# Reworked start-up loads and normalisation, and shared the second layer's normalised input between the query and key/value modulations

A Trainium2 kernel in raw Bass, reviewed for correctness before it was run.

## The reference

~~~python
import jax, jax.numpy as jnp
from jax import lax
import numpy as np
D_MODEL = 2048
BATCH = 1
SEQ = 256
DEPTH = 2
N_A = DEPTH // 2
N_B = DEPTH - N_A
CONV_WIDTH = 31
N_HEADS = 16
QK_NOPE_DIM = 128
QK_ROPE_DIM = 64
V_HEAD_DIM = 128
KV_LORA_RANK = 512
Q_LORA_RANK = 512
ROPE_THETA = 10000.0
Q_BLOCK = 128
D_FF = 4 * D_MODEL
EPS = 1e-6
NEG = -1e30
kernel_name = "yoco_conformer_mla_hybrid"
def rms_norm(x, g):
    xf = x.astype(jnp.float32)
    y = xf * lax.rsqrt(jnp.mean(xf * xf, axis=-1, keepdims=True) + EPS)
    return (y * g.astype(jnp.float32)).astype(x.dtype)
def layer_norm(x, g, b):
    xf = x.astype(jnp.float32)
    mu = jnp.mean(xf, axis=-1, keepdims=True)
    var = jnp.mean(jnp.square(xf - mu), axis=-1, keepdims=True)
    y = (xf - mu) * lax.rsqrt(var + EPS)
    return (y * g.astype(jnp.float32) + b.astype(jnp.float32)).astype(x.dtype)
def adaln(c, w, b, n):
    m = jax.nn.silu(c) @ w + b
    return jnp.split(m, n, axis=-1)
def modulate(h, shift, scale):
    return h * (1.0 + scale[:, None, :]) + shift[:, None, :]
def rope_tables(positions, dtype):
    inv = 1.0 / (ROPE_THETA ** (jnp.arange(0, QK_ROPE_DIM, 2, dtype=jnp.float32) / QK_ROPE_DIM))
    ang = positions.astype(jnp.float32)[..., None] * inv
    return jnp.cos(ang).astype(dtype), jnp.sin(ang).astype(dtype)
def apply_rope(x, cos, sin):
    x1, x2 = jnp.split(x, 2, axis=-1)
    return jnp.concatenate([x1 * cos - x2 * sin, x2 * cos + x1 * sin], axis=-1)
def conformer_conv(h, w_in, b_in, dw, dw_b, ln_g, ln_b, w_out, b_out):
    u = jax.nn.glu(h @ w_in + b_in, axis=-1)
    u = lax.conv_general_dilated(
        u, dw[:, None, :], window_strides=(1,), padding=[(CONV_WIDTH - 1, 0)],
        dimension_numbers=("NWC", "WIO", "NWC"), feature_group_count=D_MODEL) + dw_b
    u = jax.nn.silu(layer_norm(u, ln_g, ln_b))
    return u @ w_out + b_out
def mla_attention(q_nope, q_rope, k_nope, k_rope, v):
    b, s, h, _ = q_nope.shape
    nblk = s // Q_BLOCK
    scale = (QK_NOPE_DIM + QK_ROPE_DIM) ** -0.5
    qn = q_nope.reshape(b, nblk, Q_BLOCK, h, QK_NOPE_DIM).transpose(1, 0, 2, 3, 4)
    qr = q_rope.reshape(b, nblk, Q_BLOCK, h, QK_ROPE_DIM).transpose(1, 0, 2, 3, 4)
    key_pos = jnp.arange(s)
    def one_block(args):
        i, qn_b, qr_b = args
        sc = (jnp.einsum("bqhd,bkhd->bhqk", qn_b, k_nope)
              + jnp.einsum("bqhd,bkd->bhqk", qr_b, k_rope)).astype(jnp.float32) * scale
        q_pos = i * Q_BLOCK + jnp.arange(Q_BLOCK)
        mask = key_pos[None, :] <= q_pos[:, None]
        sc = jnp.where(mask[None, None], sc, NEG)
        p = jax.nn.softmax(sc, axis=-1).astype(v.dtype)
        return jnp.einsum("bhqk,bkhd->bqhd", p, v)
    out = lax.map(one_block, (jnp.arange(nblk), qn, qr))
    return out.transpose(1, 0, 2, 3, 4).reshape(b, s, h * V_HEAD_DIM)
def setup_inputs(seed: int = 0) -> dict:
    key = jax.random.key(seed)
    ks = iter(jax.random.split(key, 64))
    D = D_MODEL
    def nrm(shape, scale):
        return jax.random.normal(next(ks), shape, jnp.float32) * scale
    def gain(shape):
        return 1.0 + nrm(shape, 0.02)
    x = jax.random.normal(next(ks), (BATCH, SEQ, D), jnp.float32)
    c = jax.random.normal(next(ks), (BATCH, D), jnp.float32)
    positions = (jnp.arange(SEQ, dtype=jnp.int32)[None, :]
                 + jax.random.randint(next(ks), (BATCH, 1), 0, 1024, dtype=jnp.int32))
    ada_s = 0.1 * D ** -0.5
    return {
        "x": x, "c": c, "positions": positions,
        "w_ada_mix": nrm((DEPTH, D, 3 * D), ada_s), "b_ada_mix": nrm((DEPTH, 3 * D), 0.01),
        "w_ada_mlp": nrm((DEPTH, D, 3 * D), ada_s), "b_ada_mlp": nrm((DEPTH, 3 * D), 0.01),
        "g_pre_mix": gain((DEPTH, D)), "g_post_mix": gain((DEPTH, D)),
        "g_pre_mlp": gain((DEPTH, D)), "g_post_mlp": gain((DEPTH, D)),
        "conv_w_in": nrm((N_A, D, 2 * D), D ** -0.5), "conv_b_in": nrm((N_A, 2 * D), 0.01),
        "conv_dw": nrm((N_A, CONV_WIDTH, D), CONV_WIDTH ** -0.5), "conv_dw_b": nrm((N_A, D), 0.01),
        "conv_ln_g": gain((N_A, D)), "conv_ln_b": nrm((N_A, D), 0.01),
        "conv_w_out": nrm((N_A, D, D), D ** -0.5), "conv_b_out": nrm((N_A, D), 0.01),
        "w_ada_kv": nrm((D, 2 * D), ada_s), "b_ada_kv": nrm((2 * D,), 0.01), "g_kv": gain((D,)),
        "w_dkv": nrm((D, KV_LORA_RANK), D ** -0.5), "g_ckv": gain((KV_LORA_RANK,)),
        "w_kr": nrm((D, QK_ROPE_DIM), D ** -0.5),
        "w_uk": nrm((KV_LORA_RANK, N_HEADS * QK_NOPE_DIM), KV_LORA_RANK ** -0.5),
        "w_uv": nrm((KV_LORA_RANK, N_HEADS * V_HEAD_DIM), KV_LORA_RANK ** -0.5),
        "w_dq": nrm((N_B, D, Q_LORA_RANK), D ** -0.5), "g_cq": gain((N_B, Q_LORA_RANK)),
        "w_uq": nrm((N_B, Q_LORA_RANK, N_HEADS * (QK_NOPE_DIM + QK_ROPE_DIM)), Q_LORA_RANK ** -0.5),
        "w_o": nrm((N_B, N_HEADS * V_HEAD_DIM, D), (N_HEADS * V_HEAD_DIM) ** -0.5),
        "mlp_w_up": nrm((DEPTH, D, D_FF), D ** -0.5),
        "mlp_w_down": nrm((DEPTH, D_FF, D), D_FF ** -0.5),
    }
def reference(x, c, positions,
              w_ada_mix, b_ada_mix, w_ada_mlp, b_ada_mlp,
              g_pre_mix, g_post_mix, g_pre_mlp, g_post_mlp,
              conv_w_in, conv_b_in, conv_dw, conv_dw_b, conv_ln_g, conv_ln_b, conv_w_out, conv_b_out,
              w_ada_kv, b_ada_kv, g_kv,
              w_dkv, g_ckv, w_kr, w_uk, w_uv,
              w_dq, g_cq, w_uq, w_o,
              mlp_w_up, mlp_w_down):
    b, s, _ = x.shape
    cos, sin = rope_tables(positions, x.dtype)
    h = x
    k_nope = k_rope = v = None
    for l in range(DEPTH):
        shift, scale, gate = adaln(c, w_ada_mix[l], b_ada_mix[l], 3)
        hn = modulate(rms_norm(h, g_pre_mix[l]), shift, scale)
        if l < N_A:
            y = conformer_conv(hn, conv_w_in[l], conv_b_in[l], conv_dw[l], conv_dw_b[l],
                               conv_ln_g[l], conv_ln_b[l], conv_w_out[l], conv_b_out[l])
        else:
            j = l - N_A
            if j == 0:
                kv_shift, kv_scale = adaln(c, w_ada_kv, b_ada_kv, 2)
                kvn = modulate(rms_norm(h, g_kv), kv_shift, kv_scale)
                c_kv = rms_norm(kvn @ w_dkv, g_ckv)
                k_nope = (c_kv @ w_uk).reshape(b, s, N_HEADS, QK_NOPE_DIM)
                v = (c_kv @ w_uv).reshape(b, s, N_HEADS, V_HEAD_DIM)
                k_rope = apply_rope(kvn @ w_kr, cos, sin)
            c_q = rms_norm(hn @ w_dq[j], g_cq[j])
            q = (c_q @ w_uq[j]).reshape(b, s, N_HEADS, QK_NOPE_DIM + QK_ROPE_DIM)
            q_nope = q[..., :QK_NOPE_DIM]
            q_rope = apply_rope(q[..., QK_NOPE_DIM:], cos[:, :, None, :], sin[:, :, None, :])
            y = mla_attention(q_nope, q_rope, k_nope, k_rope, v) @ w_o[j]
        h = h + gate[:, None, :] * rms_norm(y, g_post_mix[l])
        shift, scale, gate = adaln(c, w_ada_mlp[l], b_ada_mlp[l], 3)
        hn = modulate(rms_norm(h, g_pre_mlp[l]), shift, scale)
        y = jnp.square(jax.nn.relu(hn @ mlp_w_up[l])) @ mlp_w_down[l]
        h = h + gate[:, None, :] * rms_norm(y, g_post_mlp[l])
    return h
_drawn_inputs = setup_inputs
def setup_inputs(seed=0):
    import zlib
    import numpy as np
    out = dict(_drawn_inputs(seed))
    spreads = {}
    factors = {'b_ada_mix': 3.95,
     'b_ada_mlp': 4.01,
     'g_pre_mix': 8.0,
     'g_post_mix': 8.0,
     'g_pre_mlp': 8.0,
     'g_post_mlp': 8.0,
     'conv_b_in': 8.0,
     'conv_dw_b': 8.0,
     'conv_ln_g': 8.0,
     'conv_ln_b': 8.0,
     'conv_b_out': 8.0,
     'b_ada_kv': 8.0,
     'g_kv': 8.0,
     'g_ckv': 8.0,
     'g_cq': 8.0}
    for name, (base, spread) in spreads.items():
        noise = np.random.default_rng([zlib.crc32(name.encode()), seed]).standard_normal(out[name].shape)
        drawn = base * np.exp(spread * noise) if base else spread * noise
        out[name] = __import__('jax').numpy.asarray(drawn.astype(out[name].dtype))
    for name, factor in factors.items():
        out[name] = (out[name] * factor).astype(out[name].dtype)
    return out
~~~

## The kernel before

This version passed the check below.

Parts that the change does not touch are left out, as marked.

~~~python
from collections import namedtuple
from contextlib import ExitStack
import concourse.bass as bass
import numpy as np
from concourse import mybir
P = 128
D = 2048
T = 256
NT = D // P
WIDTH = 31
HEADS, NOPE, ROPE, VDIM, RANK = 16, 128, 64, 128, 512
RT = RANK // P
FF = 4 * D
CHUNKS = FF // D
THETA = 10000.0
EPS = 1e-6
SCALE = float(NOPE + ROPE) ** -0.5
NEG = -1e30
PIECE = 2048
GT = 4
GP = NT // 4
G_OUT, G_MLP0 = 0, 4
G_DQ = G_MLP0 + 2 * GT * CHUNKS
G_KR, G_DKV, G_WO = G_DQ + 1, G_DQ + 2, G_DQ + 3
G_MLP1 = G_WO + 4
N_IN, N_OUT, N_MLP0 = 0, 32, 48
N_DQ = N_MLP0 + 8 * GP * CHUNKS
N_KR = N_DQ + GP
N_DKV = N_KR + 1
N_PAIR = N_DKV + GP
N_WO = N_PAIR + HEADS
N_MLP1 = N_WO + 4 * GP
N_ALL = N_MLP1 + 8 * GP * CHUNKS
M_MIX0, M_MLP0, M_KV, M_MIX1, M_MLP1 = 0, 48, 96, 128, 176
M_ALL = 224
IN_GROUPS = 2 * NT // GT
START_GROUPS = 4
PE_TAPS = 14
A_START, A_CONV, A_UP, A_DOWN = 32, 4, 2, 3
A_IN, A_LN, A_OUT, A_M0 = 32, 64, 68, 80
A_OUT_GROUP = 3
A_DKV = A_M0 + GT * (CHUNKS * (A_UP + A_DOWN) + 1)
A_PAIR = A_DKV + 4
A_PER_PAIR, A_WO_GROUP = 3, 4
A_WO = A_PAIR + A_PER_PAIR * HEADS // 2
A_M1 = A_WO + 4 * A_WO_GROUP
C_BADA = 0
C_PREMIX, C_POSTMIX, C_PREMLP, C_POSTMLP = 224, 256, 288, 320
C_CONV = 352
CONV = GT + 2 * (WIDTH + 1)
C_LNG = C_CONV + IN_GROUPS * CONV
C_LNB, C_BOUT, C_GKV = C_LNG + 16, C_LNG + 32, C_LNG + 48
C_GCKV, C_GCQ = C_LNG + 64, C_LNG + 68
C_ALL = C_LNG + 72
K_INV, K_SIGN, K_IDENT, K_MASK = 0, 1, 2, 130
K_ALL = K_MASK + 3 * P
S_H0, S_MU, S_VAR, S_Y0, S_H1, S_Y1, S_H2, S_CQ, S_CKV, S_Y2, S_H3, S_Y3 = range(12)
SQUARES = [4, 0, 4, 4, 4, 4, 4, 1, 1, 4, 4, 4]
BATCHES = [4, 1, 4, 1, 4, 1, 4, 1, 1, 1, 4, 1]
PARTIALS = [0, 0, 0, 3, 0, 3, 0, 0, 0, 3, 0, 3]
# ... lines 61 to 77 left out
def trunk(nc, x_t, c, pos, cols_d, consts_d, w_stream, ada_stream, out_t):
    f32, f32r, i32 = mybir.dt.float32, mybir.dt.float32r, mybir.dt.int32
    ALU, ACT, AX = mybir.AluOpType, mybir.ActivationFunctionType, mybir.AxisListType
    ctx = ExitStack()
    with ctx:
        def sb(name, shape, dt=f32):
            return ctx.enter_context(nc.sbuf_tensor(name, shape, dt))
        def sem(name):
            return ctx.enter_context(nc.semaphore(name))
        h = sb("h", [P, NT, T])
        with (nc.sbuf_tensor("diag0", [P, 2, PE_TAPS, P], f32) as diag0, nc.sbuf_tensor("xn_end", [P, NT * T * 2 - 2 * PE_TAPS * P], f32),
              nc.sbuf_tensor("xf", [P, NT, T], f32) as xf, nc.sbuf_tensor("diag1", [P, 2, PE_TAPS, P], f32) as diag1):
# ... lines 90 to 120 left out
        ps = ctx.enter_context(nc.psum_tensor("ps", [P, 8, 512], f32))
# ... lines 122 to 153 left out
        taps = sem("taps")
        squares = sem("squares")
        partial = sem("partial")
        total = sem("total")
        root_ready = sem("root_ready")
        rstd_ready = sem("rstd_ready")
        y_scaled = sem("y_scaled")
        gates_ready = sem("gates_ready")
        start_normed = sem("start_normed")
        coef_ready = sem("coef_ready")
        centred = sem("centred")
        scaled = sem("scaled")
        silu_done = sem("silu_done")
        h_ready = sem("h_ready")
        xf_ready = sem("xf_ready")
        xhi = sem("xhi")
        x_ready = sem("x_ready")
        step_done = sem("step_done")
        trig = sem("trig")
        ang = sem("ang")
        kv_copied = sem("kv_copied")
        q_copied = sem("q_copied")
        q_ready = sem("q_ready")
        q_step = sem("q_step")
        scores = sem("scores")
        masked = sem("masked")
        maxed = sem("maxed")
        exps = sem("exps")
        sums_inverted = sem("sums_inverted")
        probs_ready = sem("probs_ready")
        turned = sem("turned")
# ... lines 185 to 195 left out
        LAST_OF = {G_MLP0: S_Y0, G_DQ: S_Y1, G_MLP1: S_Y2, G_MLP1 + 8 * CHUNKS: S_Y3}
# ... lines 197 to 204 left out
        TAP_BANKS = (4, 5, 7, 4, 5, 7, 0, 2)
        LOAD_LEAD = 4
# ... lines 207 to 245 left out
        def _(sp):
            def load_w(p):
                s, n = p.static % 4, p.static
                if not p.loops and n < 4:
                    sp.wait_ge(ada_used, n + 3)
                elif n - 4 < N_OUT:
                    sp.wait_ge(native_used, value(p, -3))
                else:
                    sp.wait_ge(lo_ready, value(p, -3 - N_OUT, 2))
                sp.dma_start(raw[:, s, :], w_stream[value(p)]).then_inc(w_loaded[s], 16)
            def load_a(a):
                s = a.static % 2
                sp.wait_ge(ada_used, value(a, -1))
                sp.dma_start(ada[:, s, :], ada_stream[value(a)]).then_inc(ada_loaded[s], 16)
            def load_start(a):
                if 2 <= a < 6:
                    sp.dma_start(raw[:, a - 2, :], ada_stream[a]).then_inc(w_loaded[a - 2], 16)
                else:
                    if a >= 6:
                        sp.wait_ge(ada_used, a - 5 if a < 8 else a - 1)
                    sp.dma_start(ada[:, a % 2, :], ada_stream[a]).then_inc(ada_loaded[a % 2], 16)
            sp.dma_start(cb[:, :], c.rearrange("(o n) -> o n", o=1).broadcast_to([P, D])).then_inc(c_loaded, 16)
            sp.dma_start(cols[:, :], cols_d).then_inc(small_loaded, 16)
            sp.dma_start(consts[:, :], consts_d).then_inc(small_loaded, 16)
            sp.dma_start(posi[:, :], pos.rearrange("(o n) -> o n", o=1).broadcast_to([P, T])).then_inc(small_loaded, 16)
            for q in range(5):
                for k in range(8):
                    if q < 4:
                        load_start(8 * q + k)
                        if q == 0 and k % 2:
                            sp.dma_start(h[:, 2 * k - 2:2 * k + 2, :], x_t[:, 2 * k - 2:2 * k + 2, :]).then_inc(h_loaded[k // 2], 16)
                    if q and k % 2:
                        load_w(fixed(4 * (q - 1) + k // 2))
            def group(kind, g, n, a, per, t, u, q):
                run_order(group_order(GP, per, LOAD_LEAD), n, a, load_w, load_a)
            for k in range(IN_GROUPS):
                order = [x for x in group_order(GP, A_CONV, 0) if x[0] == "a" or k < IN_GROUPS - START_GROUPS]
                run_order(order, fixed(N_IN + GP * (START_GROUPS + k)), fixed(A_IN + A_CONV * k), load_w, load_a)
            for k in range(LOAD_LEAD):
                load_w(fixed(N_OUT + k))
            for k in range(A_OUT - A_LN):
                load_a(fixed(A_LN + k))
            for k in range(4):
                group("out", None, fixed(N_OUT + GP * k), fixed(A_OUT + A_OUT_GROUP * k), A_OUT_GROUP, fixed(k), None, k)
            mlp(sp, group, G_MLP0, N_MLP0, A_M0, A_UP, A_DOWN, A_UP + 1, 0)
            run_order(group_order(GP, 0, LOAD_LEAD), fixed(N_DQ), None, load_w, load_a)
# ... lines 292 to 302 left out
            for q in range(4):
                sp.wait_ge(h_ready, 12 + q + 1)
                sp.dma_start(out_t[:, 4 * q:4 * q + 4, :], h[:, 4 * q:4 * q + 4, :]).then_inc(stored, 16)
            sp.wait_ge(stored, 64)
        @block.scalar
        def _(act):
            def split_hi(p):
                s, d = p.static % 4, p.static % 2
                act.wait_ge(w_loaded[s], value(turn(p, 4), 2, 16))
                for half in range(2):
                    at = slice(half * PIECE // 2, (half + 1) * PIECE // 2)
                    wait(act, split_used, value(p, -N_OUT, 2) - 3 + half)
                    act.activation(wsp[:, d, 0, at], raw[:, s, at], ACT.Copy).then_inc(hi_ready, 1)
            def halves(g, n, b, tiles=4, pieces=GP):
                act.wait_ge(split_used, value(n, pieces - N_OUT, 2))
                wait(act, summed, value(g))
                act.activation(s1[:, 0:tiles, :], ps[:, b:b + tiles, T:2 * T], ACT.Copy).then_inc(low_copied, 1)
            def quarter(buf, q):
                return buf[:, 4 * q:4 * q + 4, :]
            def square_y(k, q, g):
                act.wait_ge(evac_done, g + 1)
                wait(act, partial, before(PARTIALS, k) + q)
                act.activation(s3[:, :, :], quarter(y, q), ACT.Square).then_inc(squares, 1)
                act.wait_ge(squares, before(SQUARES, k) + q + 1)
                act.wait_ge(gates_ready, {S_Y0: 1, S_Y1: 2, S_Y2: 3, S_Y3: 4}[k])
                for t in range(4 * q, 4 * q + 4):
                    last = act.activation(y[:, t, :], y[:, t, :], ACT.Copy, scale=co_g[:, t:t + 1])
                last.then_inc(y_scaled, 1)
            def group(kind, g, n, a, per, t, u, q):
# ... lines 332 to 336 left out
                if kind == "up":
                    act.wait_ge(evac_done, value(g, 1))
                    act.activation(hid[:, bass.ds(value(t, 0, 4), 4), 0, :], s2[:, :, :], ACT.Copy).then_inc(hid_hi, 1)
                elif q is not None:
                    square_y(LAST_OF[g.static - q + 4], q, g.static)
            def square(k, q, src, ready, at):
                act.wait_ge(ready, at)
                wait(act, total, before(BATCHES, k) + q - 1)
                act.activation((s3, s0)[q % 2][:, :, :], src, ACT.Square).then_inc(squares, 1)
            def load_root_table():
# ... lines 347 to 351 left out
            def shifted(dst, cb_, i):
                for q in range(4):
                    act.wait_ge(xf_ready, i + q + 1)
                    for t in range(4 * q, 4 * q + 4):
                        last = act.activation(dst[:, t, 0, :], y[:, t, :], ACT.Identity, bias=cb_[:, t:t + 1])
                    last.then_inc(xhi, 1)
            act.wait_ge(c_loaded, 16)
            act.activation(cb[:, :], cb[:, :], ACT.Silu).then_inc(c_ready, 1)
            act.wait_ge(ang, 1)
            act.activation(table[64:128, :], rstd[64:128, :], ACT.Sin, scale=consts[64:128, K_SIGN:K_SIGN + 1]).then_inc(trig, 1)
            act.wait_ge(ang, 2)
            act.activation(table[0:64, :], root[0:64, :], ACT.Sin, scale=-1.0, bias=epsc[0:64, 1:2]).then_inc(trig, 1)
            for q in range(4):
                square(S_H0, q, quarter(h, q), h_loaded[q], 16)
            take_root(S_H0, D)
            def diagonals(g):
                wait(act, pe_taps, g - 1)
                for t in range(2):
                    for w in range(PE_TAPS):
                        c0 = C_CONV + CONV * g + GT + t * (WIDTH + 1) + w
                        made = act.activation(diag[g % 2][:, t, w, :], ident, ACT.Copy, scale=cols[:, c0:c0 + 1])
                made.then_inc(diag_ready, 1)
            def gate_half(g):
                wait(act, native_used, product_end(g))
                wait(act, u_ready, g - 1)
                for t in range(2):
                    c0 = C_CONV + CONV * g + 2 + t
# ... lines 379 to 391 left out
            act.wait_ge(total, before(BATCHES, S_MU + 1))
            act.wait_ge(rstd_ready, inverses(S_H0))
            load_root_table()
            act.activation(root[:, :], ps[:, sum_bank[S_MU], 0:T], ACT.Copy, scale=1.0 / D).then_inc(root_ready, 1)
            for q in range(4):
                square(S_VAR, q, quarter(y, q), centred, q + 1)
            take_root(S_VAR, D)
            for q in range(4):
# ... lines 400 to 404 left out
                act.wait_ge(silu_done, q + 1)
                act.activation(hid[:, 4 * q:4 * q + 4, 0, :], quarter(y, q), ACT.Copy).then_inc(xhi, 1)
            load_root_table()
            for k in range(4):
                group("out", fixed(G_OUT + k), fixed(N_OUT + GP * k), None, 0, None, None, k)
            def post_and_pre(ky, kh, r, outs):
                take_root(ky, D)
                if kh is None:
                    return
                for q in range(4):
                    square(kh, q, quarter(h, q), h_ready, 4 * r + q + 1)
                take_root(kh, D)
                for dst, cb_, i in outs:
                    shifted(dst, cb_, i)
            post_and_pre(S_Y0, S_H1, 0, [(xn, co_b, 0)])
            mlp(act, group, G_MLP0, N_MLP0, A_M0, A_UP, A_DOWN, A_UP + 1, 0)
            post_and_pre(S_Y1, S_H2, 1, [(hid, co_b2, 4)])
            split_hi(fixed(N_DQ + 2))
            split_hi(fixed(N_DQ + 3))
            shifted(xn, co_b, 8)
            split_hi(fixed(N_DQ + 4))
            split_hi(fixed(N_DQ + 5))
            halves(fixed(G_DQ), fixed(N_DQ), banks_of(G_DQ))
            def rank_square(k, i, at):
                act.wait_ge(evac_done, at)
                wait(act, total, before(BATCHES, k))
                act.activation(s3[:, :, :], quarter(y, 2 * i), ACT.Square).then_inc(squares, 1)
            def rank_high(i, dst):
                act.wait_ge(xf_ready, 12 + i + 1)
                act.activation(dst[:, :, 0, :], quarter(y, 2 * i), ACT.Copy).then_inc(xhi, 1)
            split_hi(fixed(N_KR + 2))
            rank_square(S_CQ, 0, G_DQ + 1)
            halves(fixed(G_KR), fixed(N_KR), banks_of(G_KR), 1, 1)
            split_hi(fixed(N_DKV + 2))
            take_root(S_CQ, RANK)
            rank_high(0, cq)
            for k in (3, 4, 5):
                split_hi(fixed(N_DKV + k))
            halves(fixed(G_DKV), fixed(N_DKV), banks_of(G_DKV))
            rank_square(S_CKV, 1, G_DKV + 1)
            take_root(S_CKV, RANK)
            rank_high(1, ckv)
            def evac_q(p):
                act.wait_ge(split_used, value(p, 0, 4) + 2 * (N_PAIR - N_OUT + 1))
                act.wait_ge(x_ready, 18)
                wait(act, scores, value(p))
                act.activation(qn, ps[:, 2, :].rearrange("p (j n) -> p j n", j=2), ACT.Copy).then_inc(q_copied, 1)
            def evac_kv(p):
                b = p.static % 2
                act.wait_ge(split_used, value(p, 1, 4) + 2 * (N_PAIR - N_OUT))
                wait(act, scores, value(p))
                act.activation(kn, ps[:, 0, :].rearrange("p (j n) -> p j n", j=2), ACT.Copy)
                wait(act, o_done, value(p, -1))
                act.activation(vv[:, b], ps[:, 1, :].rearrange("p (j n) -> p j n", j=2), ACT.Copy).then_inc(kv_copied, 1)
            def pair(p, n, more):
                split_hi(ahead(n, 3))
# ... lines 461 to 475 left out
                act.wait_ge(turned, value(p, 1))
                wait(act, o_done, value(p))
                act.activation(prt, ps[:, 6:8, 0:3 * P], ACT.Copy).then_inc(prt_ready, 1)
                if more:
                    split_hi(ahead(n, 4))
                    evac_kv(ahead(p, 1))
                act.wait_ge(o_done, value(p, 1))
                act.activation(hid[:, bass.ds(value(p, 0, 2), 2), 0, :], ps[:, 2, :].rearrange("p (j n) -> p j n", j=2), ACT.Copy).then_inc(o_hi, 1)
            evac_q(fixed(0))
            split_hi(fixed(N_PAIR + 2))
            evac_kv(fixed(0))
            looped(act, 3, lambda i: [pair(at_loop(k, (2, i)), at_loop(N_PAIR + 2 * k, (4, i)), True) for k in range(2)])
            pair(fixed(6), fixed(N_PAIR + 12), True)
            pair(fixed(7), fixed(N_PAIR + 14), False)
            load_root_table()
            for k in range(4):
                group("wo", fixed(G_WO + k), fixed(N_WO + GP * k), None, 0, None, None, k)
            post_and_pre(S_Y2, S_H3, 2, [(xn, co_b, 14)])
            mlp(act, group, G_MLP1, N_MLP1, A_M1, 1, 0, 1, 16)
            post_and_pre(S_Y3, None, 3, [])
        @block.vector
        def _(ve):
            steps = [0]
            def step(ins):
                steps[0] += 1
                ins.then_inc(step_done, 1)
            def settled():
                ve.wait_ge(step_done, steps[0])
            def split_lo(p):
                s, d = p.static % 4, p.static % 2
                for half in range(2):
                    at = slice(half * PIECE // 2, (half + 1) * PIECE // 2)
                    ve.wait_ge(hi_ready, value(p, -N_OUT, 2) + half + 1)
                    ve.tensor_tensor(wsp[:, d, 1, at], raw[:, s, at], wsp[:, d, 0, at].bitcast(f32), ALU.subtract).then_inc(lo_ready, 1)
            def mod_column(a):
                if not a.loops:
# ... lines 512 to 520 left out
            def reduce_ada(a):
                s = a.static % 2
                ve.wait_ge(ada_loaded[s], value(turn(ahead(a, -4), 2), 1, 16))
                ve.tensor_tensor_reduce(out=ada[:, s, :], in0=ada[:, s, :], in1=cb[:, :], scale=1.0, scalar=0.0,
                                        op0=ALU.mult, op1=ALU.add, accum_out=mod_column(a)).then_inc(ada_used, 1)
            def add_halves(g, b):
                ve.wait_ge(low_copied, value(g, 1))
                wait(ve, evac_done, value(g))
                ve.tensor_tensor(s0[:, :, :], ps[:, b:b + 4, 0:T], s1[:, :, :], ALU.add).then_inc(summed, 1)
                ve.wait_ge(summed, value(g, 1))
            def sum_quarter(k, q):
                ve.wait_ge(squares, before(SQUARES, k) + q + 1)
                ve.tensor_reduce(s2[:, q, :], s3[:, :, :].rearrange("p t n -> p n t"), AX.X, ALU.add).then_inc(partial, 1)
            def group(kind, g, n, a, per, t, u, q):
                order = group_order(GP, per)
# ... lines 536 to 546 left out
                if kind == "out":
                    bias = cols[:, C_BOUT + 4 * q:C_BOUT + 4 * q + 4].rearrange("p (t o) -> p t o", o=1).broadcast_to([P, 4, T])
                    ve.tensor_tensor(quarter(y, q), s0[:, :, :], bias, ALU.add).then_inc(evac_done, 1)
                elif kind == "wo":
                    ve.tensor_copy(quarter(y, q), s0[:, :, :]).then_inc(evac_done, 1)
                elif kind == "down":
                    ve.wait_ge(y_cleared, 1 if g.static < G_DQ else 2)
                    ve.tensor_tensor(y[:, at, :], y[:, at, :], s0[:, :, :], ALU.add).then_inc(evac_done, 1)
                if kind != "up":
                    run_order(late, n, a, split_lo, reduce_ada)
                    return
                done = value(u) + value(t)
                ve.scalar_tensor_tensor(s2[:, :, :], s0[:, :, :], 0.0, s0[:, :, :], ALU.max, ALU.mult).then_inc(evac_done, 1)
                ve.wait_ge(hid_hi, done + 1)
                ve.tensor_tensor(hid[:, at, 1, :], s2[:, :, :], hid[:, at, 0, :].bitcast(f32), ALU.subtract).then_inc(hid_ready, 1)
# ... lines 562 to 576 left out
            def gate_gain(k):
# ... lines 578 to 583 left out
                settled()
                ve.tensor_tensor(co_g[:, :], co_g[:, :], cols[:, gain:gain + NT], ALU.mult).then_inc(gates_ready, 1)
            def times_gain(ca, r):
                wait(ve, h_ready, 4 * r)
                for t in range(NT):
                    last = ve.tensor_scalar(y[:, t, :], h[:, t, :], ca[:, t:t + 1], None, ALU.mult)
                step(last)
            def modulated(k, dst, cb_, i):
                settled()
                def times(q):
                    ve.tensor_tensor(quarter(y, q), quarter(y, q), wide(rstd), ALU.mult).then_inc(xf_ready, 1)
                times(0)
                for q in range(4):
                    if q < 3:
                        times(q + 1)
                    ve.wait_ge(xhi, i + q + 1)
                    for t in range(4 * q, 4 * q + 4):
                        last = ve.scalar_tensor_tensor(dst[:, t, 1, :], y[:, t, :], cb_[:, t:t + 1], dst[:, t, 0, :].bitcast(f32),
                                                       ALU.add, ALU.subtract)
                    last.then_inc(x_ready, 1)
            def residual(k, r):
                invert(k)
# ... lines 606 to 609 left out
                for q in range(4):
# ... lines 611 to 613 left out
                    ve.wait_ge(step_done, at)
                    ve.tensor_tensor(quarter(h, q), quarter(h, q), quarter(y, q), ALU.add).then_inc(h_ready, 1)
            ve.memset(epsc[:, 0:1], EPS)
            ve.memset(epsc[:, 1:2], float(np.pi / 2))
# ... lines 618 to 635 left out
            below = float(np.nextafter(np.float32(np.pi), np.float32(0)))
            ve.tensor_scalar(rstd[:, :], rstd[:, :], below, -below, ALU.min, ALU.max).then_inc(ang, 1)
            ve.wait_ge(ang, 1)
            ve.scalar_tensor_tensor(root[:, :], rstd[:, :], -1.0, rstd[:, :], ALU.mult, ALU.max).then_inc(ang, 1)
            ve.wait_ge(c_ready, 1)
            for q in range(4):
                for a in range(8 * q, 8 * q + 8):
                    m = M_MIX0 + 4 * q + a % 4 + (NT if a % 8 >= 4 else 0)
                    if 2 <= a < 6:
                        buf = raw[:, a - 2, :]
                        ve.wait_ge(w_loaded[a - 2], 16)
                    else:
                        buf = ada[:, a % 2, :]
                        ve.wait_ge(ada_loaded[a % 2], 16 if a < 2 else 16 * ((a - 4) // 2 + 1))
                    ve.tensor_tensor_reduce(out=buf, in0=buf, in1=cb[:, :], scale=1.0, scalar=0.0,
                                            op0=ALU.mult, op1=ALU.add, accum_out=mod[:, m:m + 1]).then_inc(ada_used, 1)
                if q == 0:
                    invert(S_H0)
                    for k in range(4):
                        ve.tensor_tensor(quarter(y, k), quarter(h, k), wide(rstd), ALU.mult).then_inc(start_normed, 1)
                ve.wait_ge(ada_used, 8 * q + 8)
                at = slice(4 * q, 4 * q + 4)
                shift, scale = slice(M_MIX0 + 4 * q, M_MIX0 + 4 * q + 4), slice(M_MIX0 + NT + 4 * q, M_MIX0 + NT + 4 * q + 4)
                step(ve.tensor_tensor(co_b[:, at], mod[:, shift], cols[:, shift], ALU.add))
                step(ve.tensor_tensor(co_a[:, at], mod[:, scale], cols[:, scale], ALU.add))
                settled()
                ve.scalar_tensor_tensor(co_a[:, at], co_a[:, at], 1.0, cols[:, C_PREMIX + 4 * q:C_PREMIX + 4 * q + 4],
                                        ALU.add, ALU.mult).then_inc(coef_ready, 1)
            def accumulator(g):
                return (s2, s0)[g // 2 % 2][:, 2 * (g % 2):2 * (g % 2) + 2, :]
            OWN = 2 * (WIDTH - PE_TAPS)
            def gated(g):
                ve.wait_ge(sig_ready, g + 1)
                wait(ve, taps, OWN * (g - 3))
                wait(ve, pe_taps, g - 3)
                for t in range(2):
                    c0 = C_CONV + CONV * g + t
# ... lines 673 to 680 left out
            def add_taps(g):
# ... lines 682 to 687 left out
                for w in range(PE_TAPS, WIDTH):
# ... lines 689 to 691 left out
                    for t in range(2):
                        acc, u = accumulator(g)[:, t, :], ubuf[:, g % 4, t, w:w + T]
                        c0 = C_CONV + CONV * g + GT + t * (WIDTH + 1)
                        if w == PE_TAPS:
                            ve.tensor_scalar(acc, u, cols[:, c0 + w:c0 + w + 1], cols[:, c0 + WIDTH:c0 + WIDTH + 1],
                                             ALU.mult, ALU.add).then_inc(taps, 1)
                            continue
                        ve.wait_ge(taps, OWN * g + 2 * (w - PE_TAPS - 1) + t + 1)
                        ve.scalar_tensor_tensor(acc, u, cols[:, c0 + w:c0 + w + 1], acc, ALU.mult, ALU.add).then_inc(taps, 1)
            for kind, g in ("g0", "g1", "g2", "g3", "t0", "g4", "t1", "t2", "t3", "g5", "t4", "g6", "t5", "g7", "t6", "t7"):
                (gated if kind == "g" else add_taps)(int(g))
# ... lines 703 to 707 left out
            ve.wait_ge(conv_done, IN_GROUPS)
            ve.wait_ge(root_ready, S_MU + 1)
            for q in range(4):
                ve.tensor_tensor(quarter(y, q), quarter(y, q), wide(root), ALU.subtract).then_inc(centred, 1)
            reduce_ada(fixed(A_LN + 1))
            reduce_ada(fixed(A_LN + 2))
            invert(S_VAR)
            for q in range(4):
                ve.tensor_tensor(quarter(y, q), quarter(y, q), wide(rstd), ALU.mult).then_inc(scaled, 1)
            for q in range(4):
                ve.wait_ge(xhi, q + 1)
                ve.tensor_tensor(hid[:, 4 * q:4 * q + 4, 1, :], quarter(y, q), hid[:, 4 * q:4 * q + 4, 0, :].bitcast(f32),
                                 ALU.subtract).then_inc(x_ready, 1)
            reduce_ada(fixed(A_LN + 3))
            for k in range(4):
                group("out", fixed(G_OUT + k), fixed(N_OUT + GP * k), fixed(A_OUT + A_OUT_GROUP * k), A_OUT_GROUP, fixed(k), None, k)
            ve.wait_ge(evac_done, G_MLP0)
            ve.wait_ge(ada_used, A_M0)
            scale_shift(co_a, co_b, M_MLP0, C_PREMLP)
            residual(S_Y0, 0)
            times_gain(co_a, 1)
            invert(S_H1)
            modulated(S_H1, xn, co_b, 4)
            ve.wait_ge(x_ready, 8)
            mlp(ve, group, G_MLP0, N_MLP0, A_M0, A_UP, A_DOWN, A_UP + 1, 0)
            ve.wait_ge(evac_done, G_DQ)
            ve.wait_ge(ada_used, A_DKV)
            scale_shift(co_a2, co_b2, M_MIX1, C_PREMIX + NT)
            scale_shift(co_a, co_b, M_KV, C_GKV)
            residual(S_Y1, 1)
            times_gain(co_a2, 2)
            invert(S_H2)
            modulated(S_H2, hid, co_b2, 8)
            split_lo(fixed(N_DQ + 2))
            ve.wait_ge(x_ready, 12)
            times_gain(co_a, 2)
            split_lo(fixed(N_DQ + 3))
            modulated(S_H2, xn, co_b, 12)
            split_lo(fixed(N_DQ + 4))
            split_lo(fixed(N_DQ + 5))
            def rank_sum(g, i):
                add_halves(fixed(g), banks_of(g))
                ve.wait_ge(x_ready, 16)
                ve.tensor_copy(quarter(y, 2 * i), s0[:, :, :]).then_inc(evac_done, 1)
            def rank_norm(k, i, gain, dst):
                invert(k)
                step(ve.tensor_tensor(quarter(y, 2 * i), quarter(y, 2 * i), wide(rstd), ALU.mult))
                settled()
                for t in range(RT):
                    last = ve.tensor_scalar(y[:, 8 * i + t, :], y[:, 8 * i + t, :], cols[:, gain + t:gain + t + 1], None, ALU.mult)
                last.then_inc(xf_ready, 1)
                ve.wait_ge(xhi, 16 + i + 1)
                ve.tensor_tensor(dst[:, :, 1, :], quarter(y, 2 * i), dst[:, :, 0, :].bitcast(f32), ALU.subtract).then_inc(x_ready, 1)
            rank_sum(G_DQ, 0)
            split_lo(fixed(N_KR + 2))
            b = banks_of(G_KR)
            ve.wait_ge(low_copied, G_KR + 1)
            ve.wait_ge(evac_done, G_KR)
            ve.tensor_tensor(s0[:, 0, :], ps[:, b, 0:T], s1[:, 0, :], ALU.add).then_inc(summed, 1)
            ve.wait_ge(summed, G_KR + 1)
            step(ve.tensor_tensor(s2[0:ROPE, 0, :], s0[0:ROPE, 0, :], table[0:ROPE, :], ALU.mult))
            step(ve.tensor_tensor(s2[0:ROPE, 1, :], s0[ROPE:P, 0, :], table[ROPE:P, :], ALU.mult))
            settled()
            ve.tensor_tensor(krope[:, :], s2[0:ROPE, 0, :], s2[0:ROPE, 1, :], ALU.add).then_inc(evac_done, 1)
            split_lo(fixed(N_DKV + 2))
            rank_norm(S_CQ, 0, C_GCQ, cq)
            reduce_ada(fixed(A_DKV))
            reduce_ada(fixed(A_DKV + 1))
            split_lo(fixed(N_DKV + 3))
            reduce_ada(fixed(A_DKV + 2))
            reduce_ada(fixed(A_DKV + 3))
            split_lo(fixed(N_DKV + 4))
            split_lo(fixed(N_DKV + 5))
            rank_sum(G_DKV, 1)
            rank_norm(S_CKV, 1, C_GCKV, ckv)
            def rotate_q(p):
                ve.wait_ge(split_used, value(p, 0, 4) + 2 * (N_PAIR - N_OUT + 1))
                wait(ve, scores, value(p))
                tab = table[:, :].rearrange("p (o n) -> p o n", o=1).broadcast_to([P, 2, T])
                both = ps[:, 3, :].rearrange("p (j n) -> p j n", j=2)
                wait(ve, q_ready, value(p))
                ve.tensor_tensor(s2[0:ROPE, 0:2, :], both[0:ROPE], tab[0:ROPE], ALU.mult).then_inc(q_step, 1)
                ve.tensor_tensor(s2[0:ROPE, 2:4, :], both[ROPE:P], tab[ROPE:P], ALU.mult).then_inc(q_step, 1)
                ve.wait_ge(q_step, value(p, 1, 2))
                ve.tensor_tensor(qr, s2[0:ROPE, 0:2, :], s2[0:ROPE, 2:4, :], ALU.add).then_inc(q_ready, 1)
            def pair(p, n, a, more):
                ve.wait_ge(scores, value(p, 1))
                wait(ve, turned, value(p))
                ve.tensor_tensor(pr, ps[:, 4:6, 0:3 * P], mask.broadcast_to([P, 2, 3 * P]), ALU.add).then_inc(masked, 1)
                ve.wait_ge(masked, value(p, 1))
                ve.tensor_reduce(stat[:, 0, :, 0], pr[:, :, 0:P], AX.X, ALU.max)
                ve.tensor_reduce(stat[:, 0, :, 1], pr[:, :, P:3 * P], AX.X, ALU.max).then_inc(maxed, 1)
                ve.wait_ge(maxed, value(p, 0, 2) + 1)
                ve.tensor_scalar(stat[:, 0, :, :], stat[:, 0, :, :], -SCALE, None, ALU.mult).then_inc(maxed, 1)
                split_lo(ahead(n, 3))
                ve.wait_ge(exps, value(p, 1))
# ... lines 804 to 812 left out
                ve.tensor_tensor(hid[:, at, 1, :], ps[:, 2, :].rearrange("p (j n) -> p j n", j=2), hid[:, at, 0, :].bitcast(f32),
                                 ALU.subtract).then_inc(o_ready, 1)
                for k in range(2, A_PER_PAIR):
                    reduce_ada(ahead(a, k))
# ... lines 817 to 832 left out
            modulated(S_H3, xn, co_b, 18)
            ve.wait_ge(x_ready, 22)
            mlp(ve, group, G_MLP1, N_MLP1, A_M1, 1, 0, 1, 16)
            ve.wait_ge(evac_done, G_MLP1 + 8 * CHUNKS)
            residual(S_Y3, 3)
        @block.gpsimd
        def _(pool):
            for at in (8, 22):
                pool.wait_ge(x_ready, at)
                pool.memset(y[:, :, :], 0.0).then_inc(y_cleared, 1)
        @block.tensor
        def _(pe):
            def product(g, n, src, ready, at, between=None):
                b = 4 * (g.static % 2)
                wait(pe, summed, value(g, -1))
                for j in range(GP):
                    if between and j in between:
# ... lines 850 to 906 left out
            pe.wait_ge(small_loaded, 48)
            sum_quarters(S_H0)
            def unsplit(g, n, j):
                s = n % 4
                pe.wait_ge(w_loaded[s], 16 * (n // 4 + 2))
                for k in range(4):
                    for o in range(GT):
                        kt, at_w = 4 * j + k, slice((k * GT + o) * P, (k * GT + o + 1) * P)
                        last = pe.matmul(ps[:, in_bank(g) + o // 2, T * (o % 2):T * (o % 2) + T], raw[:, s, at_w], xf[:, kt, :],
                                         start=kt == 0 and o % 2 == 0, stop=kt == NT - 1 and o % 2 == 1, skip_group_check=True)
                last.then_inc(native_used, 1)
            for j in range(GP):
                pe.wait_ge(xin_ready, j + 1)
                for g in range(START_GROUPS):
                    if g == 3 and j == 0:
                        pe.wait_ge(start_normed, 4)
                    unsplit(g, 4 * j + g, j)
            def in_product(g):
                pe.wait_ge(u_ready, {4: 1, 5: 2, 6: 5, 7: 6}[g])
                for j in range(GP):
                    unsplit(g, GP * g + j, j)
            def add_taps(g):
                pe.wait_ge(diag_ready, g + 1)
                pe.wait_ge(u_ready, max(g + 1, START_GROUPS))
                if g < 6:
                    wait(pe, conv_done, g - 2)
                for t in range(2):
                    for w in range(PE_TAPS):
                        last = pe.matmul(ps[:, TAP_BANKS[g], T * t:T * t + T], diag[g % 2][:, t, w, :], ubuf[:, g % 4, t, w:w + T],
                                         start=w == 0, stop=w == PE_TAPS - 1)
                last.then_inc(pe_taps, 1)
# ... lines 938 to 956 left out
            for kt in range(NT):
                if kt % 4 == 0:
                    pe.wait_ge(x_ready, 12 + kt // 4 + 1)
                if kt % 8 == 0:
                    pe.wait_ge(lo_ready, 2 * (N_KR - N_OUT) + kt // 8 + 1)
# ... lines 962 to 983 left out
            def project_q(p, n):
                wait(pe, q_copied, value(p))
                wait(pe, q_ready, value(p))
                wait(pe, o_ready, value(p, -1))
                d = n.static % 2
                pe.wait_ge(lo_ready, value(n, 1 - N_OUT, 2))
# ... lines 990 to 1112 left out
def _constants():
    k = np.zeros((P, K_ALL), np.float32)
    inv = 1.0 / (np.float32(THETA) ** (np.arange(0, ROPE, 2, dtype=np.float32) / np.float32(ROPE)))
    k[:, K_INV] = np.tile(inv.astype(np.float32), 4)
# ... lines 1117 to 1122 left out
def kernel(**inputs):
# ... lines 1124 to 1137 left out
    args = [nc.dram_tensor(n, v.shape, mybir.dt.from_np(v.dtype), kind="ExternalInput").ap() for n, v in arrays.items()]
    out = nc.dram_tensor("out_t", (P, NT, T), mybir.dt.float32, kind="ExternalOutput").ap()
# ... lines 1140 to 1144 left out
~~~

## The change

The change shortens two serial stretches. At the start, all of `h` is loaded ahead of the adaLN weights, and the first normalisation is interleaved with the first eight adaLN reductions. Before the attention layer, `h` is normalised once into `y`. The scalar engine then forms both modulated inputs (`hid` and `xn`) as scale-and-bias activations into `s1`/`s2` and writes their high parts, while the vector engine only subtracts to get the low parts. The vector engine's splits and adaLN reductions around the two rank projections are reordered to sit closer to their consumers.

~~~diff
--- before.py
+++ after.py
@@ -165,8 +165,9 @@
         scaled = sem("scaled")
         silu_done = sem("silu_done")
         h_ready = sem("h_ready")
         xf_ready = sem("xf_ready")
+        input_made = sem("input_made")
         xhi = sem("xhi")
         x_ready = sem("x_ready")
         step_done = sem("step_done")
         trig = sem("trig")
@@ -267,14 +268,14 @@
             sp.dma_start(cb[:, :], c.rearrange("(o n) -> o n", o=1).broadcast_to([P, D])).then_inc(c_loaded, 16)
             sp.dma_start(cols[:, :], cols_d).then_inc(small_loaded, 16)
             sp.dma_start(consts[:, :], consts_d).then_inc(small_loaded, 16)
             sp.dma_start(posi[:, :], pos.rearrange("(o n) -> o n", o=1).broadcast_to([P, T])).then_inc(small_loaded, 16)
+            for q in range(4):
+                sp.dma_start(h[:, 4 * q:4 * q + 4, :], x_t[:, 4 * q:4 * q + 4, :]).then_inc(h_loaded[q], 16)
             for q in range(5):
                 for k in range(8):
                     if q < 4:
                         load_start(8 * q + k)
-                        if q == 0 and k % 2:
-                            sp.dma_start(h[:, 2 * k - 2:2 * k + 2, :], x_t[:, 2 * k - 2:2 * k + 2, :]).then_inc(h_loaded[k // 2], 16)
                     if q and k % 2:
                         load_w(fixed(4 * (q - 1) + k // 2))
             def group(kind, g, n, a, per, t, u, q):
                 run_order(group_order(GP, per, LOAD_LEAD), n, a, load_w, load_a)
@@ -417,21 +418,36 @@
                 for dst, cb_, i in outs:
                     shifted(dst, cb_, i)
             post_and_pre(S_Y0, S_H1, 0, [(xn, co_b, 0)])
             mlp(act, group, G_MLP0, N_MLP0, A_M0, A_UP, A_DOWN, A_UP + 1, 0)
-            post_and_pre(S_Y1, S_H2, 1, [(hid, co_b2, 4)])
+            post_and_pre(S_Y1, S_H2, 1, [])
+            def modulate(dst, ca, cb_, q, i):
+                buf, made = (s1, s2)[q % 2], i - 8 + q + 1
+                act.wait_ge(xf_ready, 4 + q + 1)
+                wait(act, x_ready, i + q - 1 if made > 2 else 0)
+                for t in range(4):
+                    k = 4 * q + t
+                    last = act.activation(buf[:, t, :], y[:, k, :], ACT.Identity, scale=ca[:, k:k + 1], bias=cb_[:, k:k + 1])
+                last.then_inc(input_made, 1)
+                act.wait_ge(input_made, made)
+                act.activation(dst[:, 4 * q:4 * q + 4, 0, :], buf[:, :, :], ACT.Copy).then_inc(xhi, 1)
+            for q in range(4):
+                modulate(hid, co_a2, co_b2, q, 8)
             split_hi(fixed(N_DQ + 2))
+            modulate(xn, co_a, co_b, 0, 12)
+            modulate(xn, co_a, co_b, 1, 12)
             split_hi(fixed(N_DQ + 3))
-            shifted(xn, co_b, 8)
+            modulate(xn, co_a, co_b, 2, 12)
+            modulate(xn, co_a, co_b, 3, 12)
             split_hi(fixed(N_DQ + 4))
             split_hi(fixed(N_DQ + 5))
             halves(fixed(G_DQ), fixed(N_DQ), banks_of(G_DQ))
             def rank_square(k, i, at):
                 act.wait_ge(evac_done, at)
                 wait(act, total, before(BATCHES, k))
                 act.activation(s3[:, :, :], quarter(y, 2 * i), ACT.Square).then_inc(squares, 1)
             def rank_high(i, dst):
-                act.wait_ge(xf_ready, 12 + i + 1)
+                act.wait_ge(xf_ready, 8 + i + 1)
                 act.activation(dst[:, :, 0, :], quarter(y, 2 * i), ACT.Copy).then_inc(xhi, 1)
             split_hi(fixed(N_KR + 2))
             rank_square(S_CQ, 0, G_DQ + 1)
             halves(fixed(G_KR), fixed(N_KR), banks_of(G_KR), 1, 1)
@@ -489,9 +505,9 @@
             pair(fixed(7), fixed(N_PAIR + 14), False)
             load_root_table()
             for k in range(4):
                 group("wo", fixed(G_WO + k), fixed(N_WO + GP * k), None, 0, None, None, k)
-            post_and_pre(S_Y2, S_H3, 2, [(xn, co_b, 14)])
+            post_and_pre(S_Y2, S_H3, 2, [(xn, co_b, 10)])
             mlp(act, group, G_MLP1, N_MLP1, A_M1, 1, 0, 1, 16)
             post_and_pre(S_Y3, None, 3, [])
         @block.vector
         def _(ve):
@@ -648,12 +664,12 @@
                         buf = ada[:, a % 2, :]
                         ve.wait_ge(ada_loaded[a % 2], 16 if a < 2 else 16 * ((a - 4) // 2 + 1))
                     ve.tensor_tensor_reduce(out=buf, in0=buf, in1=cb[:, :], scale=1.0, scalar=0.0,
                                             op0=ALU.mult, op1=ALU.add, accum_out=mod[:, m:m + 1]).then_inc(ada_used, 1)
-                if q == 0:
-                    invert(S_H0)
-                    for k in range(4):
-                        ve.tensor_tensor(quarter(y, k), quarter(h, k), wide(rstd), ALU.mult).then_inc(start_normed, 1)
+                    if a == 1:
+                        invert(S_H0)
+                    if a in (1, 3, 5, 7):
+                        ve.tensor_tensor(quarter(y, a // 2), quarter(h, a // 2), wide(rstd), ALU.mult).then_inc(start_normed, 1)
                 ve.wait_ge(ada_used, 8 * q + 8)
                 at = slice(4 * q, 4 * q + 4)
                 shift, scale = slice(M_MIX0 + 4 * q, M_MIX0 + 4 * q + 4), slice(M_MIX0 + NT + 4 * q, M_MIX0 + NT + 4 * q + 4)
                 step(ve.tensor_tensor(co_b[:, at], mod[:, shift], cols[:, shift], ALU.add))
@@ -734,16 +750,27 @@
             ve.wait_ge(ada_used, A_DKV)
             scale_shift(co_a2, co_b2, M_MIX1, C_PREMIX + NT)
             scale_shift(co_a, co_b, M_KV, C_GKV)
             residual(S_Y1, 1)
-            times_gain(co_a2, 2)
+            wait(ve, h_ready, 8)
             invert(S_H2)
-            modulated(S_H2, hid, co_b2, 8)
+            def normed(q):
+                ve.tensor_tensor(quarter(y, q), quarter(h, q), wide(rstd), ALU.mult).then_inc(xf_ready, 1)
+            def low_part(dst, q, i):
+                ve.wait_ge(xhi, i + q + 1)
+                ve.tensor_tensor(dst[:, 4 * q:4 * q + 4, 1, :], (s1, s2)[q % 2][:, :, :], dst[:, 4 * q:4 * q + 4, 0, :].bitcast(f32),
+                                 ALU.subtract).then_inc(x_ready, 1)
+            normed(0)
+            for q in range(4):
+                if q < 3:
+                    normed(q + 1)
+                low_part(hid, q, 8)
             split_lo(fixed(N_DQ + 2))
-            ve.wait_ge(x_ready, 12)
-            times_gain(co_a, 2)
+            low_part(xn, 0, 12)
+            low_part(xn, 1, 12)
             split_lo(fixed(N_DQ + 3))
-            modulated(S_H2, xn, co_b, 12)
+            low_part(xn, 2, 12)
+            low_part(xn, 3, 12)
             split_lo(fixed(N_DQ + 4))
             split_lo(fixed(N_DQ + 5))
             def rank_sum(g, i):
                 add_halves(fixed(g), banks_of(g))
@@ -770,17 +797,17 @@
             settled()
             ve.tensor_tensor(krope[:, :], s2[0:ROPE, 0, :], s2[0:ROPE, 1, :], ALU.add).then_inc(evac_done, 1)
             split_lo(fixed(N_DKV + 2))
             rank_norm(S_CQ, 0, C_GCQ, cq)
+            split_lo(fixed(N_DKV + 3))
             reduce_ada(fixed(A_DKV))
+            split_lo(fixed(N_DKV + 4))
             reduce_ada(fixed(A_DKV + 1))
-            split_lo(fixed(N_DKV + 3))
+            rank_sum(G_DKV, 1)
+            split_lo(fixed(N_DKV + 5))
             reduce_ada(fixed(A_DKV + 2))
+            rank_norm(S_CKV, 1, C_GCKV, ckv)
             reduce_ada(fixed(A_DKV + 3))
-            split_lo(fixed(N_DKV + 4))
-            split_lo(fixed(N_DKV + 5))
-            rank_sum(G_DKV, 1)
-            rank_norm(S_CKV, 1, C_GCKV, ckv)
             def rotate_q(p):
                 ve.wait_ge(split_used, value(p, 0, 4) + 2 * (N_PAIR - N_OUT + 1))
                 wait(ve, scores, value(p))
                 tab = table[:, :].rearrange("p (o n) -> p o n", o=1).broadcast_to([P, 2, T])
@@ -918,9 +945,9 @@
             for j in range(GP):
                 pe.wait_ge(xin_ready, j + 1)
                 for g in range(START_GROUPS):
                     if g == 3 and j == 0:
-                        pe.wait_ge(start_normed, 4)
+                        pe.wait_ge(root_ready, 1)
                     unsplit(g, 4 * j + g, j)
             def in_product(g):
                 pe.wait_ge(u_ready, {4: 1, 5: 2, 6: 5, 7: 6}[g])
                 for j in range(GP):
~~~

## The check

The check is the build for the chip, then a run in the instruction-level simulator with its race detector on. The run must end, and the outputs must be finite and agree with the reference within bounds. The ways it can end:

A. it passes
B. a data race: two accesses to the same memory (SBUF, PSUM or DRAM) that nothing orders, a PSUM bank conflict among them
C. a semaphore race: a wait that different increments can meet, or an increment or clear that is not ordered with a wait and can change what the wait sees
D. deadlock or hang: instructions wait on each other for ever, whether the build finds the cycle, the simulator stops, or the run times out
E. NaN or inf turns up in an output or on the way
F. wrong values: finite, but they differ from the reference by more than the check allows
G. a read of memory that was never written or still holds another tile's data, or an access out of bounds
H. the build refuses the kernel: no space, an operand or instruction that the hardware rules do not allow, or a check of the builder such as low-precision accumulation
I. the chip stops the program with an error

## The review, before the run

**Start-up.** All four `h` loads now precede `load_start`, so `invert(S_H0)` after `a == 1` depends on no load that itself waits for `ada_used`. There is no cycle. The `ada_used` order is unchanged, so the waits `n + 3`, `a - 5` and `a - 1` still hold. `coef_ready` still follows all four `start_normed` products in program order.

**PE group 3.** The wait becomes `root_ready >= 1`. The code shown suggests it protects the PSUM sums that the scalar engine reads to make `root`, and `root_ready` reports that read. `xin_ready` was already waited on and very likely implies it. Safe as far as visible.

**Counts.**
- `xf_ready`: 4 from S_H1, 5..8 from `normed`, 9 and 10 from the ranks, 11..14 from S_H3. `8 + i + 1` and `(xn, co_b, 10)` match.
- `xhi`: 9..12 for `hid`, 13..16 for `xn`, then 17 and 18. Unchanged.
- `x_ready`: 9..12, 13..16, 17, 18, 22. The gpsimd thresholds 8 and 22 still hold.
- `input_made`: 1..8, with `made = i - 8 + q + 1`. It orders the high copy after the four activations.

**`y`.** `normed` writes after `h_ready >= 8`. The scalar engine reads quarters after `xf_ready` 5..8. `rank_sum` overwrites after `x_ready >= 16`, which implies `xhi` 16 and so every scalar read. Safe.

**`co_a`, `co_b`, `co_a2`, `co_b2`.** Their writes are steps issued before the residual. The `step_done` waits there and `h_ready >= 8` should cover them before `xf_ready` 5. Probably safe, though `scale_shift` is hidden.

**Numerics and dtype.** `buf` holds fp32 `y*ca + cb`, the high part is its rounded copy, and the low part is `buf - high`. This is consistent.

**`s1`/`s2` inside the eight trips.** Reuse waits for `x_ready >= i + q - 1`. Trip 3 waits for 9, trip 5 for 11, trip 7 for 13 and trip 8 for 14. Each is the low part of two trips earlier. First use is ordered by `evac_done` and the S_Y1 total.

**`s1` after the trips. This deserves the least trust.** `low_part(xn, 2, 12)` on the vector engine reads `s1`, since `q % 2 == 0`, and its completion is `x_ready` 15. The next writer is the scalar engine in `halves(fixed(G_DQ), ...)`: `act.activation(s1[:, 0:tiles, :], ...)`.

The scalar waits between trip 7 and that write that might order it are:
- trip 8: `x_ready >= 14`, one short;
- `split_hi(N_DQ + 4)` and `split_hi(N_DQ + 5)`: `w_loaded`, and `split_used` for pieces `N_DQ + 2` and `N_DQ + 3`;
- `halves`: `split_used >= 2*(N_DQ + 4 - N_OUT)` and `summed >= G_DQ`, the previous group's sum.

`split_used` could order it only through PE. PE needs `lo_ready` of piece `N_DQ + 3` and the `hid` parts, up to `x_ready` 12. The vector engine issues `split_lo(fixed(N_DQ + 3))` before `low_part(xn, 2, 12)`, so that chain ends before the read. PE's waits on `x_ready` 13..16 belong to the later KR product.

The load of `N_DQ + 5` needs only the low split of `N_DQ + 1`. `summed` `G_DQ + 1` comes after the halves copy. No path leads from the read to the write.

In likely timing the read finishes several microseconds earlier, so values would probably be right. A detector working from semaphore order should still report a write-after-read conflict. The old code never read `s1` here. `s2` is fine, because its next writer is the vector engine, after `x_ready >= 16`.

**Rank reordering.** `split_lo(N_DKV + 3)` and `split_lo(N_DKV + 4)` precede `rank_sum`, so PE can finish DKV. `split_hi(N_DKV + 5)` precedes `halves(G_DKV)` on the scalar engine and needs no later vector work. A hang would need the hidden DMA order to hold `N_DKV + 4` behind late adaLN loads. That is unlikely.

Chances: A 13, B 76, C 1, D 4, E 1, F 3, G 1, H 1, I 0.
Forecast: B

## The result

The version failed with a data race.

~~~text
RaceCondition: Single-core race (core 0)
WRITE(s1) without proper synchronization with prior op READ(s1) which is DVE instruction #1209, but this WRITE is only synchronized with DVE instructions through #1208.
Prior Instruction I-5683 : DVE TensorTensor wait:S[xhi]>=15 out=[dt.float32r@xn_set+4352:[[8192, 128], [512, 4], [1, 256]]] in=[dt.float32@s1_set:[[1024, 128], [1, 1024]], dt.float32@xn_set+4096:[[8192, 128], [512, 4], [1, 256]]] op=AluOpType.subtract  update:S[x_ready]++1
Current Instruction I-2764 : ACT Activation wait:S[summed]>=36 out=[dt.float32@s1_set:[[1024, 128], [1, 1024]]] in=[dt.float32@ps_set+256:[[4096, 128], [512, 4], [1, 256]], 0, 1, 0] func=ActivationFunctionType.Copy  update:S[low_copied]++1
~~~

## The repair

A later version passed the same check. Against the failing version:

~~~diff
--- before.py
+++ after.py
@@ -434,18 +434,19 @@
                 modulate(hid, co_a2, co_b2, q, 8)
             split_hi(fixed(N_DQ + 2))
             modulate(xn, co_a, co_b, 0, 12)
             modulate(xn, co_a, co_b, 1, 12)
             split_hi(fixed(N_DQ + 3))
             modulate(xn, co_a, co_b, 2, 12)
             modulate(xn, co_a, co_b, 3, 12)
             split_hi(fixed(N_DQ + 4))
             split_hi(fixed(N_DQ + 5))
+            act.wait_ge(x_ready, 16)
             halves(fixed(G_DQ), fixed(N_DQ), banks_of(G_DQ))
             def rank_square(k, i, at):
                 act.wait_ge(evac_done, at)
                 wait(act, total, before(BATCHES, k))
                 act.activation(s3[:, :, :], quarter(y, 2 * i), ACT.Square).then_inc(squares, 1)
             def rank_high(i, dst):
                 act.wait_ge(xf_ready, 8 + i + 1)
                 act.activation(dst[:, :, 0, :], quarter(y, 2 * i), ACT.Copy).then_inc(xhi, 1)
             split_hi(fixed(N_KR + 2))
~~~

## Why

The fault is a write-after-read conflict on `s1`, between the vector engine's last read of it in the new modulation and the scalar engine's next write in `halves`.

**The two instructions.**
- The tool's prior instruction is a DVE subtract that waits for `xhi` 15, reads all of `s1`, reads `xn` from element 4096 and increments `x_ready`.
- In `low_part(dst, q, i)` the wait is `xhi >= i + q + 1`. With `i` 12, the value 15 gives `q` = 2. Tile 8 of `xn` starts at 8 × 512 = 4096, which agrees.
- So this is `low_part(xn, 2, 12)`. It reads `(s1, s2)[q % 2]`, which is `s1`, and brings `x_ready` to 15.
- The current instruction is an ACT copy from PSUM to `s1` that waits for `summed` 36 and increments `low_copied`. `G_DQ` is 4 + 2·4·4 = 36, so it is the write in `halves(fixed(G_DQ), fixed(N_DQ), banks_of(G_DQ))`.

**Why nothing orders them.** In the old code the shown modulation before this product did not use `s1`. The wait on `summed` 36 covered the previous group's `add_halves`. The change makes `s1` a staging buffer for `modulate` but leaves the guard in `halves` unchanged.

Inside `modulate`, reuse is guarded by `x_ready >= i + q - 1`. The eighth trip (`xn`, `q` = 3) waits for 12 + 3 − 1 = 14. That trip writes `s2`, so 14 is enough for it. No ninth trip exists to wait for 15 on behalf of `s1`.

The scalar engine's remaining waits before the write go another way:
- `split_hi(fixed(N_DQ + 5))` and `halves` both end at `split_used` 2·(N_DQ + 4 − N_OUT).
- That count covers the use of pieces through `N_DQ + 3`, which depends on their low splits.
- On the vector engine `split_lo(fixed(N_DQ + 3))` stands immediately before `low_part(xn, 2, 12)`.

The chain therefore reaches the instruction just ahead of the read and stops. The tool says the same: the read is DVE instruction #1209 and the write is synchronized only through #1208. By code order #1208 is the second half of that split, though the tool does not name it.

**The repair.** One line, `act.wait_ge(x_ready, 16)`, is placed directly before `halves`. Value 15 is the completion of the offending read and 16 that of the following `low_part(xn, 3, 12)`. By these counts 15 would be enough for `s1` (not run).

The wait adds no cycle. The vector engine's path to 16 needs `xhi` 16 and the high halves through piece `N_DQ + 3`. The scalar engine issues all of these before the new wait.

This is a real ordering of write after read, so it cures the fault. Nothing else differs between the two versions. The start-up loads, the `root_ready` wait on the tensor engine, the renumbered `xf_ready` waits and the reordered rank work all stay in the passing version and have nothing to do with the failure.

**Not settled.** No run shows the write overtaking the read, nor whether any output value was wrong in the failing version.

## On a chip

The Trainium skill, in "Trainium Architecture — The Big Picture", states that engines run as independent processors ordered only by semaphores and that unsynchronised access to the same memory is a real hazard, so the conflict is real on a chip. If the scalar copy came early, the low part of quarter 2 of `xn` would be computed from `halves` data and the key/value projections would be wrong. In code order the write stands behind the eighth `modulate` trip, two high splits and the use of piece `N_DQ + 3`, so harm is probably rare; no chip run is shown.

## The review in hindsight

The review was right, and named both ends of the conflict. The deciding step was to continue past the eight trips to the next writer of `s1` and list the scalar waits in between that might order it: "trip 8: `x_ready >= 14`, one short", then `split_used` and `summed`.

It then closed the indirect paths, the load of `N_DQ + 5` among them. For the one through `split_used` it noticed that `split_lo(fixed(N_DQ + 3))` is issued before `low_part(xn, 2, 12)`, so the chain through the tensor engine ends one instruction too early. The tool's pair #1208 and #1209 is that same observation.

One flaw is that "the read finishes several microseconds earlier" gives a figure that no printed run or calculation supports. The order of events makes a large margin plausible, but the number was not worked out. It did not affect the forecast.

## What to carry to other kernels

When a scratch buffer gains a new reader, find its next writer anywhere later in the program and check that the writer's waits cover that reader, not only the readers it had before. With two alternating buffers, each guard looks two uses back, so no guard inside the loop covers the last read of each buffer, and the code after it must order the next write behind that read. Follow an indirect chain to the exact instruction it proves finished: here it ended one vector instruction before the read.
